# A change to a kernel

A Trainium2 kernel in Tile for eight cores. Each change is traced through the code before it is run; then its result is given, and at the end why.

## The inputs

From the reference program:

~~~python
D_MODEL = 1024
BATCH = 1
SEQ = 1024
DEPTH = 1
N_ATT_HEADS = 4
ATT_DK = 64
ATT_DV = 2 * ATT_DK
ATT_QK_W = N_ATT_HEADS * 2 * ATT_DK
ATT_V_W = N_ATT_HEADS * ATT_DV
Q_BLOCK = 128
CHUNK = 128
SGU_GROUPS = 4
SGU_GROUP_DIM = 128
SGU_W = SGU_GROUPS * SGU_GROUP_DIM
IN_W = 2 * ATT_QK_W + ATT_V_W + 2 * SGU_W
BRANCH_W = ATT_V_W + SGU_W
N_EXPERTS = 16
CAP_FACTOR = 2
D_FF_EXPERT = 2048
EPS = 1e-6
kernel_name = "hybrid_diffattn_sgu_ec_moe_encoder"
_drawn_inputs = setup_float32
def setup_float32(seed: int = 0) -> dict:
    key = jax.random.key(0)
    ks = jax.random.split(key, 24)
    f32 = jnp.float32
    L, D = DEPTH, D_MODEL
    nrm = lambda k, shape, scale: jax.random.normal(k, shape, f32) * scale
    return {
        "x": jax.random.normal(ks[0], (BATCH, SEQ, D), f32),
        "norm_mix_g": 1.0 + nrm(ks[1], (L, D), 0.02),
        "w_in": nrm(ks[2], (L, D, IN_W), D ** -0.5),
        "w_gate": nrm(ks[3], (L, D, 2 * D), D ** -0.5),
        "b_gate": nrm(ks[4], (L, 2 * D), 0.02),
        "lam_q1": nrm(ks[5], (L, ATT_DK), 0.1),
        "lam_k1": nrm(ks[6], (L, ATT_DK), 0.1),
        "lam_q2": nrm(ks[7], (L, ATT_DK), 0.1),
        "lam_k2": nrm(ks[8], (L, ATT_DK), 0.1),
        "subln_g": 1.0 + nrm(ks[9], (L, ATT_DV), 0.02),
        "sgu_ln_g": 1.0 + nrm(ks[10], (L, SGU_W), 0.02),
        "sgu_ln_b": nrm(ks[11], (L, SGU_W), 0.02),
        "sgu_w": nrm(ks[12], (L, SGU_GROUPS, CHUNK, CHUNK), CHUNK ** -0.5),
        "sgu_b": 1.0 + nrm(ks[13], (L, SGU_GROUPS, CHUNK), 0.02),
        "w_branch": nrm(ks[14], (L, BRANCH_W, D), (BRANCH_W // 2) ** -0.5),
        "w_out": nrm(ks[15], (L, D, D), D ** -0.5),
        "norm_ffn_g": 1.0 + nrm(ks[16], (L, D), 0.02),
        "w_router": nrm(ks[17], (L, D, N_EXPERTS), D ** -0.5),
        "w_e_gate": nrm(ks[18], (L, N_EXPERTS, D, D_FF_EXPERT), D ** -0.5),
        "w_e_up": nrm(ks[19], (L, N_EXPERTS, D, D_FF_EXPERT), D ** -0.5),
        "w_e_down": nrm(ks[20], (L, N_EXPERTS, D_FF_EXPERT, D), D_FF_EXPERT ** -0.5),
        "final_norm_g": 1.0 + nrm(ks[21], (D,), 0.02),
    }
def setup_float32(seed=0):
    import zlib
    import numpy as np
    out = dict(_drawn_inputs(seed))
    spreads = {}
    factors = {'b_gate': 8.0,
     'lam_q1': 8.0,
     'lam_k2': 3.091,
     'subln_g': 5.011,
     'sgu_ln_g': 6.726,
     'sgu_ln_b': 7.367,
     'sgu_b': 7.644,
     'norm_ffn_g': 4.49,
     'final_norm_g': 2.749}
    for name, (base, spread) in spreads.items():
        noise = np.random.default_rng([zlib.crc32(name.encode()), seed]).standard_normal(out[name].shape)
        drawn = base * np.exp(spread * noise) if base else spread * noise
        out[name] = __import__('jax').numpy.asarray(drawn.astype(out[name].dtype))
    for name, factor in factors.items():
        out[name] = (out[name] * factor).astype(out[name].dtype)
    return out
def setup_inputs():
    return {k: jnp.asarray(v).astype(jnp.bfloat16) for k, v in setup_float32(0).items()}
~~~

## The kernel

This version passes the check below.

~~~python
import numpy as np
import concourse.bass as bass
import concourse.tile as tile
from concourse import mybir
BF = mybir.dt.bfloat16
F16 = mybir.dt.float16
F32 = mybir.dt.float32
I32 = mybir.dt.int32
ACT = mybir.ActivationFunctionType
ALU = mybir.AluOpType
AX = mybir.AxisListType
G8 = [list(range(8))]
EPS = 1e-6
ALL = ("core_a", "core_b", "hbm")
def input_shard_spec():
    return {
        "x": (None, ALL, None),
        "w_e_gate": (None, ALL, None, None),
        "w_e_up": (None, ALL, None, None),
        "w_e_down": (None, ALL, None, None),
        "final_norm_g": (ALL,),
    }
def core_tables():
    pos = np.arange(1024, dtype=np.float32)
    r = np.arange(128, dtype=np.float32)
    aug = np.zeros((8, 3, 5, 1024), np.float16)
    bd = np.zeros((8, 128, 128), np.float16)
    for c in range(8):
        s = 2.0 ** (-2.0 * (c // 2 + 1))
        aug[c, 1, 0:2], aug[c, 2, 0:2] = -s * pos, 1.0
        aug[c, 0, 2:5] = 1.0
        aug[c, 1, 2], aug[c, 2, 2] = 1.0, s * pos
        aug[c, 1, 3], aug[c, 2, 3] = -1.0, -s * pos
        bd[c] = -s * np.abs(r[:, None] - r[None, :])
    return aug, bd
def sync_dep(tc, later, earlier):
    tc.add_manual_dep(
        later.ins, earlier.ins.name,
        mybir.DependencyInfo(mybir.DependencyClass.Sync, mybir.DependencyReason.DATA),
        reason="pace",
    )
def kernel(tc, ins, outs):
    nc = tc.nc
    out = outs[0]
    V, S, P, T = nc.vector, nc.scalar, nc.gpsimd, nc.tensor
    aug_np, bd_np = core_tables()
    augd = nc.inline_tensor(aug_np, name="augtab")
    bdd = nc.inline_tensor(bd_np, name="bdtab")
    cst = np.zeros((128, 1152 + 8), np.float16)
    cst[:, 0:128] = np.eye(128)
    cst[:, 128:1152] = np.arange(1024)[None, :]
    cst[:, 1152:1160] = np.arange(8)[None, :] * 128
    cstd = nc.inline_tensor(cst, name="csttab")
    colt = np.zeros((128, 8, 2), np.float16)
    colt[:, :, 0] = np.arange(128)[:, None]
    colt[:, :, 1] = 128 * np.arange(8)[None, :]
    coltd = nc.inline_tensor(colt, name="colttab")
    selt = np.zeros((6, 2, 128), np.float16)
    selt[0:3, 0], selt[3:6, 1] = 1.0, 1.0
    seld = nc.inline_tensor(selt, name="seltab")
    trid = nc.inline_tensor(np.triu(np.ones((128, 128), np.float16), 1), name="tritab")
    RING = 22
    ctx = []
    def pool(**kw):
        p = tc.tile_pool(**kw)
        ctx.append(p)
        return p.__enter__()
    cp = pool(name="const", bufs=1)
    wp = pool(name="wring", bufs=RING)
    sp = pool(name="scratch", bufs=1)
    ps_cm = tc.tile_pool(name="psum", bufs=1, space=bass.MemoryType.PSUM)
    psum = [ps_cm.__enter__()]
    def bank(shape, dt=F32, name="bk", tag="sm"):
        n = {"sm": 1, "av": 1, "s2": 2, "s1": 2, "big": 2}[tag]
        return psum[0].tile(shape, dt, name=name, tag=tag, bufs=n)
    rot = ["sm", "av", "s2", "s2"]
    rotc = [0]
    def sm(shape, dt=F32, name="smt", tag=None):
        if tag is None:
            tag = rot[rotc[0] % len(rot)]
            rotc[0] += 1
        return bank(shape, dt, name, tag)
    def big(shape, dt=F32, name="bigt"):
        return bank(shape, dt, name, "big")
    loads = []
    def wload(src, shape):
        t = wp.tile([128, 2048], BF, name="wchunk", tag="w")
        a, b = shape
        v = t[:].rearrange("p (a b) -> p a b", a=a)
        i = nc.sync.dma_start(out=v, in_=src)
        lag = 2 if len(loads) < 46 else 3
        if len(loads) >= lag:
            sync_dep(tc, i, loads[-lag])
        loads.append(i)
        return v
    ms = tc.manual_schedule()
    ms.__enter__()
    S.preload_act_table_set("natural_log_exp_and_others")
    xt = cp.tile([128, 1024], BF, name="xt")
    nc.sync.dma_start(out=xt[:], in_=ins["x"][0])
    cf = cp.tile([128, 256], F16, name="cf")
    S.dma_start(out=cf[:], in_=cstd[:, 0:256])
    vec = cp.tile([8, 128], BF, name="vec")
    S.dma_start(out=vec[:], in_=ins["norm_mix_g"].rearrange("o (k p) -> (o k) p", p=128))
    vecb = cp.tile([25, 128], BF, name="vecb")
    wz = cp.tile([128, 512], BF, name="wz")
    V.memset(wz[:], 0.0)
    epsc = cp.tile([128, 1], F32, name="epsc")
    V.memset(epsc[:], EPS)
    pid = nc.gpsimd.partition_id()
    id16 = cf[:, 0:128]
    iota128 = cf[:, 128:256]
    win = ins["w_in"][0]
    def colchunk(w, c0):
        return wload(w[:, c0:c0 + 256].rearrange("(k p) f -> p k f", p=128), (8, 256))
    wq = [colchunk(win, 256 * i) for i in range(4)]
    dp_cm = tc.tile_pool(name="dense", bufs=1)
    dp = dp_cm.__enter__()
    aug = dp.tile([128, 5, 1024], F16, name="aug")
    V.memset(aug[64:128, :, :], 0.0)
    vaug = dp.tile([128, 8, 132], F16, name="vaug")
    V.memset(vaug[:, :, 128:132], 1.0)
    qa1, qa2, kL, kR, kD = (aug[:, i, :] for i in range(5))
    bdiag = dp.tile([128, 128], F16, name="bdiag")
    P.dma_start(out=aug[64:67, :, :], in_=augd[bass.ds(pid, 1)].rearrange("o r v f -> (o r) v f"))
    P.dma_start(out=bdiag[:], in_=bdd[bass.ds(pid, 1)].rearrange("o p f -> (o p) f"))
    def late_loads():
        lamv = dp.tile([128, 4, 64], BF, name="lamv")
        for i, n in enumerate(["lam_q1", "lam_k1", "lam_q2", "lam_k2"]):
            nc.sync.dma_start(out=lamv[:, i, :], in_=ins[n][0, :].partition_broadcast(128))
        wr = cp.tile([128, 8, 16], BF, name="wr")
        nc.sync.dma_start(out=wr[:], in_=ins["w_router"][0].rearrange("(k p) e -> p k e", p=128))
        sel = cp.tile([6, 2, 128], F16, name="sel")
        nc.sync.dma_start(out=sel[:], in_=seld[:, :, :])
        tri = cp.tile([128, 128], F16, name="tri")
        nc.sync.dma_start(out=tri[:], in_=trid[:, :])
        colb0 = cp.tile([128, 8, 2], F16, name="colb0")
        nc.sync.dma_start(out=colb0[:], in_=coltd[:, :, :])
        return lamv, wr, sel, tri, colb0
    wus = [colchunk(win, 1536 + 256 * i) for i in range(4)]
    wq += [colchunk(win, 1024 + 256 * i) for i in range(2)]
    slg = dp.tile([128, 512], BF, name="slg")
    slb = dp.tile([128, 512], BF, name="slb")
    sbb = dp.tile([128, 512], BF, name="sbb")
    sw = dp.tile([128, 4, 128], BF, name="sw")
    nc.sync.dma_start(out=slg[:], in_=ins["sgu_ln_g"][0, :].partition_broadcast(128))
    nc.sync.dma_start(out=slb[:], in_=ins["sgu_ln_b"][0, :].partition_broadcast(128))
    nc.sync.dma_start(out=sw[:], in_=ins["sgu_w"][0].rearrange("g t s -> t g s"))
    nc.sync.dma_start(out=sbb[:], in_=ins["sgu_b"][0].rearrange("g t -> (g t)").partition_broadcast(128))
    P.dma_start(out=vecb[0:16, :], in_=ins["b_gate"].rearrange("o (k p) -> (o k) p", p=128))
    P.dma_start(out=vecb[16:24, :], in_=ins["norm_ffn_g"].rearrange("o (k p) -> (o k) p", p=128))
    P.dma_start(out=vecb[24:25, :], in_=ins["subln_g"][:, :])
    wg = [colchunk(ins["w_gate"][0], 256 * i) for i in range(8)]
    lamv, wr, sel, tri, colb0 = late_loads()
    wb = [colchunk(ins["w_branch"][0], 256 * i) for i in range(4)]
    wo = []
    for h in range(2):
        for c in range(2):
            wo.append(wload(ins["w_out"][0][512 * c:512 * c + 512, 512 * h:512 * h + 512].rearrange("(k p) f -> p k f", p=128), (4, 512)))
    iota1k = cp.tile([128, 1024], F16, name="iota1k")
    nc.sync.dma_start(out=iota1k[:], in_=cstd[:, 128:1152])
    gfb = cp.tile([128, 1024], BF, name="gfb")
    nc.sync.dma_start(out=gfb[:], in_=ins["norm_ffn_g"][0, :].partition_broadcast(128))
    glb = cp.tile([128, 128], BF, name="glb")
    nc.sync.dma_start(out=glb[:], in_=ins["final_norm_g"][:].partition_broadcast(128))
    def expert_loads(e):
        g, u, d = [], [], []
        for j in range(8):
            g.append(colchunk(ins["w_e_gate"][0, e], 256 * j))
            u.append(colchunk(ins["w_e_up"][0, e], 256 * j))
        for h in range(2):
            for j in range(4):
                d.append(wload(ins["w_e_down"][0, e][512 * j:512 * j + 512, 512 * h:512 * h + 512].rearrange("(k p) f -> p k f", p=128), (4, 512)))
        return g, u, d
    idb = cp.tile([128, 128], BF, name="idb")
    V.tensor_copy(idb[:], id16)
    idf = cp.tile([128, 128], F32, name="idf")
    V.tensor_copy(idf[:], id16)
    junk = cp.tile([128, 1024], F32, name="junk")
    ss = cp.tile([128, 1], F32, name="ss")
    S.activation(junk[:], xt[:], ACT.Square, accum_out=ss[:])
    rstd = cp.tile([128, 1], F32, name="rstd")
    def rsqrt_act(dst, src, n):
        S.activation(dst, src, ACT.Ln, bias=epsc[:], scale=1.0 / n)
        S.activation(dst, dst, ACT.Exp, scale=-0.5)
    rsqrt_act(rstd[:], ss[:], 1024.0)
    def rsqrt(dst, src, n):
        m = list(dst.shape)
        y, xh, t = (sp.tile(m, F32, name="rq%d" % i, tag="rq%d" % i, bufs=2) for i in range(3))
        V.tensor_scalar(xh[:], src, 1.0 / n, EPS, ALU.mult, ALU.add)
        V.tensor_scalar(y[:].bitcast(I32), xh[:].bitcast(I32), 1, None, ALU.arith_shift_right)
        V.tensor_scalar(y[:].bitcast(I32), y[:].bitcast(I32), -1, 0x5F3759DF, ALU.mult, ALU.add)
        V.tensor_scalar(xh[:], xh[:], -0.5, None, ALU.mult)
        for it in range(2):
            if m[1] == 1:
                V.scalar_tensor_tensor(t[:], y[:], xh[:], y[:], ALU.mult, ALU.mult)
            else:
                V.tensor_tensor(t[:], y[:], y[:], ALU.mult)
                V.tensor_tensor(t[:], t[:], xh[:], ALU.mult)
            V.scalar_tensor_tensor(dst if it == 1 else y[:], t[:], 1.5, y[:], ALU.add, ALU.mult)
    def warm(n, tag="s1"):
        wt = bank([128, 512], F32, "wt", tag)
        for _ in range(n):
            T.matmul(wt[:], wz[:, 0:128], wz[:], start=True, stop=True)
    warm(10)
    vcol = cp.tile([128, 33], F32, name="vcol")
    vps = sm([128, 8], BF, name="vps", tag="av")
    T.transpose(vps[:], vec[:], idb[0:8, 0:8])
    V.tensor_copy(vcol[:, 0:8], vps[:])
    xpt = []
    for h in range(2):
        xps = sm([128, 4, 128], BF, name="xps", tag="s2")
        for k in range(4):
            T.transpose(xps[:, k, :], xt[:, 512 * h + 128 * k:512 * h + 128 * k + 128], idb[:])
        xpt.append(xps)
    rbp = sm([128, 128], name="rbp", tag="sm")
    T.matmul(rbp[:], rstd[:].broadcast_to([128, 128]), idf[:], start=True, stop=True)
    RB = dp.tile([128, 128], F32, name="RB")
    V.tensor_copy(RB[:], rbp[:])
    hT = dp.tile([128, 8, 128], F16, name="hT")
    for k in range(8):
        V.scalar_tensor_tensor(hT[:, k, :], xpt[k // 4][:, k % 4, :], vcol[:, k:k + 1], RB[:], ALU.mult, ALU.mult)
    def projT(w2, tag=None):
        pt = sm([128, 4, 128], name="projT", tag=tag)
        for c in range(4):
            for k in range(8):
                T.matmul(pt[:, c, :], w2[c // 2][:, k, 128 * (c % 2):128 * (c % 2) + 128], hT[:, k, :], start=k == 0, stop=k == 7)
        return pt
    def projN(w2):
        pt = sm([128, 512], name="projN")
        for c in range(2):
            for k in range(8):
                T.matmul(pt[:, 256 * c:256 * c + 256], hT[:, k, :], w2[c][:, k, :], start=k == 0, stop=k == 7)
        return pt
    qs = dp.tile([64, 8, 128], F16, name="qs")
    ks = dp.tile([64, 8, 128], F16, name="ks")
    vs = dp.tile([128, 8, 128], F16, name="vs")
    pq = projT(wq[0:2])
    for c in range(2):
        S.activation(qs[:, c::2, :], pq[64 * c:64 * c + 64], ACT.Copy, scale=0.125)
    pk = projT(wq[2:4])
    for c in range(2):
        V.tensor_copy(ks[:, c::2, :], pk[64 * c:64 * c + 64])
    with tc.collective(replica_groups=G8, shared_outs=[qa1[0:64, :], kL[0:64, :]], sems=1) as cc:
        (r,) = cc.sems
        n = cc.remote_dma_broadcast_einops(qa1[0:64, :].rearrange("p (r f) -> p r f", r=8), qs[:], remote_sem=r, rearrange="R p S f -> S p R f")
        n += cc.remote_dma_broadcast_einops(kL[0:64, :].rearrange("p (r f) -> p r f", r=8), ks[:], remote_sem=r, rearrange="R p S f -> S p R f")
        cc.wait_inc(r, n, acquire=[qa1[0:64, :], kL[0:64, :]])
    pu = projT(wus[0:2])
    uT = dp.tile([128, 512], F32, name="uT")
    S.activation(uT[:], pu[:].rearrange("p c t -> p (c t)"), ACT.Gelu)
    pss = projN(wus[2:4])
    sg = dp.tile([128, 512], F32, name="sg")
    S.activation(sg[:], pss[:], ACT.Gelu)
    S.preload_act_table_set("exp_and_others")
    sguT = dp.tile([128, 4, 128], F16, name="sguT")
    def v_stage():
        pv = projN(wq[4:6])
        S.activation(vs[:, 0::2, :], pv[:].rearrange("p (h f) -> p h f", h=4), ACT.Copy)
        V.tensor_copy(vs[:, 1::2, :], vs[:, 0::2, :])
        with tc.collective(replica_groups=G8, shared_outs=[vaug[:, :, 0:128]], sems=1) as cc:
            (r,) = cc.sems
            n = cc.remote_dma_broadcast_einops(vaug[:, :, 0:128], vs[:], remote_sem=r, rearrange="R p S f -> S p R f")
            cc.wait_inc(r, n, acquire=[vaug[:, :, 0:128]])
    snt = dp.tile([128, 512], F16, name="sn")
    swT = dp.tile([128, 4, 128], BF, name="swT")
    st6 = dp.tile([128, 6], F32, name="st6")
    mv = dp.tile([128, 2], F32, name="mv")
    srs = dp.tile([128, 1], F32, name="srs")
    def sgu_a():
        V.bn_stats(st6[:], sg[:])
        V.bn_aggr(mv[:], st6[:])
        yield
        y, xh, t = (dp.tile([128, 1], F32, name="sq%d" % i) for i in range(3))
        V.tensor_scalar(xh[:], mv[:, 1:2], EPS, None, ALU.add)
        V.tensor_scalar(y[:].bitcast(I32), xh[:].bitcast(I32), 1, None, ALU.arith_shift_right)
        yield
        V.tensor_scalar(y[:].bitcast(I32), y[:].bitcast(I32), -1, 0x5F3759DF, ALU.mult, ALU.add)
        V.tensor_scalar(xh[:], xh[:], -0.5, None, ALU.mult)
        yield
        for it in range(2):
            V.scalar_tensor_tensor(t[:], y[:], xh[:], y[:], ALU.mult, ALU.mult)
            yield
            V.scalar_tensor_tensor(srs[:] if it else y[:], t[:], 1.5, y[:], ALU.add, ALU.mult)
            yield
        V.tensor_scalar(sg[:], sg[:], mv[:, 0:1], srs[:], ALU.subtract, ALU.mult)
        yield
        V.tensor_tensor(sg[:], sg[:], slg[:], ALU.mult)
        yield
        V.tensor_tensor(snt[:], sg[:], slb[:], ALU.add)
        while True:
            yield
    def sgu_b():
        swp = sm([128, 4, 128], BF, name="swp", tag="sm")
        for g in range(4):
            T.transpose(swp[:, g, :], sw[:, g, :], idb[:])
        S.activation(swT[:], swp[:], ACT.Copy)
    def sgu_c():
        zps = sm([128, 4, 128], name="zps", tag="sm")
        for g in range(4):
            T.matmul(zps[:, g, :], snt[:, 128 * g:128 * g + 128], swT[:, g, :], start=True, stop=True)
        zb = dp.tile([128, 512], F32, name="zb")
        V.tensor_tensor(zb[:], zps[:].rearrange("p g t -> p (g t)"), sbb[:], ALU.add)
        V.tensor_tensor(sguT[:].rearrange("p g t -> p (g t)"), zb[:], uT[:], ALU.mult)
    tg = dp.tile([128, 16, 128], F32, name="tg")
    def gate_pe(gi, tag="sm"):
        return gi, projT(wg[2 * gi:2 * gi + 2], tag=tag)
    def gate_act(gp):
        gi, pg = gp
        for c in range(4):
            m = 4 * gi + c
            S.activation(tg[:, m, :], pg[:, c, :], ACT.Tanh, bias=bgh[:, m:m + 1], scale=0.5)
    V.tensor_copy(qa2[0:64, :], qa1[0:64, :])
    V.tensor_copy(kD[0:64, :], kL[0:64, :])
    V.tensor_copy(kR[0:64, :], kL[0:64, :])
    oall = dp.tile([128, 8, 128], F32, name="oall")
    negm = dp.tile([128, 8], F16, name="negm")
    rden = dp.tile([128, 8], F32, name="rden")
    s1t, s2t, pTt = {}, {}, {}
    def att_a(j):
        s1 = s1t[j] = bank([128, 1024], F32, "s1", "s1")
        a, b = 128 * j, 128 * j + 128
        for c0 in (0, 512):
            lo, hi = c0, min(c0 + 512, a)
            if lo < hi:
                T.matmul(s1[:, lo:hi], qa1[:, a:b], kL[:, lo:hi], start=True, stop=True)
            lo, hi = max(c0, b), c0 + 512
            if lo < hi:
                T.matmul(s1[:, lo:hi], qa1[:, a:b], kR[:, lo:hi], start=True, stop=True)
            if c0 <= a < c0 + 512:
                T.matmul(s1[:, a:b], qa1[:, a:b], kD[:, a:b], start=True, stop=False)
                T.matmul(s1[:, a:b], id16, bdiag[:], start=False, stop=True)
        V.tensor_reduce(negm[:, j:j + 1], s1[:], axis=AX.X, op=ALU.max, negate=True)
    def att_m(j):
        s2t[j] = sm([128, 4, 128], name="s2", tag="s2")
        mr = s2t[j][64:65, 0, :]
        T.matmul(mr, negm[:, j:j + 1], id16, start=True, stop=True)
        S.activation(qa2[64:65, 128 * j:128 * j + 128], mr, ACT.Copy)
    def att_b(j):
        a, b = 128 * j, 128 * j + 128
        pT = pTt[j] = dp.tile([128, 8, 128], F16, name="pT", tag="pT", bufs=4)
        for h in range(2):
            s2 = s2t[j] if h == 0 else sm([128, 4, 128], name="s2", tag="s2")
            for kt in range(4 * h, 4 * h + 4):
                kk = slice(128 * kt, 128 * kt + 128)
                kv = kL if kt < j else (kR if kt > j else kD)
                T.matmul(s2[:, kt % 4, :], kv[:, kk], qa2[:, a:b], start=True, stop=kt != j)
                if kt == j:
                    T.matmul(s2[:, kt % 4, :], id16, bdiag[:], start=False, stop=True)
            S.activation(pT[:, 4 * h:4 * h + 4, :], s2[:], ACT.Exp)
    def att_c(j, tag="av"):
        av = sm([128, 132], name="avt", tag=tag)
        for kt in range(8):
            T.matmul(av[:, 0:129], pTt[j][:, kt, :], vaug[:, kt, 0:129], start=kt == 0, stop=kt == 7)
        V.reciprocal(rden[:, j:j + 1], av[:, 128:129])
        V.tensor_scalar(oall[:, j, :], av[:, 0:128], rden[:, j:j + 1], None, ALU.mult)
    bgh = cp.tile([128, 16], F32, name="bgh")
    subg = cp.tile([128, 1], F32, name="subg")
    def vecb_cols():
        vpb = sm([128, 26], BF, name="vpb", tag="sm")
        T.transpose(vpb[:, 0:25], vecb[:], idb[0:25, 0:25])
        V.tensor_copy(vcol[:, 8:33], vpb[:, 0:25])
        V.tensor_scalar(bgh[:], vcol[:, 8:24], 0.5, None, ALU.mult)
        V.tensor_scalar(subg[:], vcol[:, 32:33], 1.0 - 0.2, None, ALU.mult)
    nlam = dp.tile([128, 1], F32, name="nlam")
    wrf = cp.tile([128, 8, 16], F32, name="wrf")
    gq = []
    def lam_a():
        lj = dp.tile([128, 2, 64], F32, name="lj")
        V.tensor_tensor(lj[:], lamv[:, 0::2, :], lamv[:, 1::2, :], ALU.mult)
        l2 = dp.tile([128, 2], F32, name="l2")
        V.tensor_reduce(l2[:], lj[:], axis=AX.X, op=ALU.add)
        le = dp.tile([128, 2], F32, name="le")
        S.activation(le[:], l2[:], ACT.Exp)
        return le
    fill = {1: [sgu_b], 2: [vecb_cols], 3: [lambda: gq.append(gate_pe(0))], 5: [lambda: gq.append(gate_pe(1))], 7: [sgu_c]}
    LAG = 3
    sgen = sgu_a()
    att_a(0)
    next(sgen)
    att_a(1)
    next(sgen)
    for j in range(8):
        att_m(j)
        if j < 6:
            att_a(j + 2)
            next(sgen)
        att_b(j)
        if j == 0:
            v_stage()
        if gq:
            gate_act(gq.pop())
        if j >= LAG:
            att_c(j - LAG)
            next(sgen)
        for f in fill.get(j, []):
            f()
    att_c(5, "sm")
    att_c(6, "av")
    att_c(7, "sm")
    le = lam_a()
    V.scalar_tensor_tensor(nlam[:], le[:, 1:2], -0.2, le[:, 0:1], ALU.add, ALU.subtract)
    V.tensor_tensor(wrf[:], wr[:], vcol[:, 24:32].unsqueeze(2).broadcast_to([128, 8, 16]), ALU.mult)
    orecv = dp.tile([128, 8, 128], F32, name="orecv")
    with tc.collective(replica_groups=G8, shared_outs=[orecv[:]], sems=1) as cc:
        (r,) = cc.sems
        n = cc.remote_dma_broadcast_einops(orecv[:], oall[:], remote_sem=r, rearrange="R p S f -> S p R f")
        cc.wait_inc(r, n, acquire=[orecv[:]])
    g2 = gate_pe(2, "s2")
    gate_act(g2)
    g3 = gate_pe(3, "s2")
    gate_act(g3)
    msg = dp.tile([128, 8, 128], F32, name="msg")
    pysg = []
    for h in range(2):
        py = sm([128, 4, 128], name="py", tag=("sm", "av")[h])
        for c in range(4):
            w = wb[2 * h + c // 2]
            for k in range(4):
                T.matmul(py[:, c, :], w[:, 4 + k, 128 * (c % 2):128 * (c % 2) + 128], sguT[:, k, :], start=k == 0, stop=k == 3)
        pysg.append(py)
    warm(8)
    at = dp.tile([128, 4, 128], F32, name="at")
    V.scalar_tensor_tensor(at[:], orecv[:, 1::2, :], nlam[:], orecv[:, 0::2, :], ALU.mult, ALU.add)
    ass = dp.tile([128, 4], F32, name="ass")
    asj = dp.tile([128, 2, 128], F32, name="asj")
    for h in range(4):
        V.scalar_tensor_tensor(asj[:, 1, :], at[:, h, :], 1.0, at[:, h, :], ALU.mult, ALU.mult, accum_out=ass[:, h:h + 1])
    rsqrt(ass[:], ass[:], 128.0)
    at16 = dp.tile([128, 4, 128], F16, name="at16")
    V.tensor_tensor(at16[:], at[:], ass[:].unsqueeze(2).broadcast_to([128, 4, 128]), ALU.mult)
    for h in range(2):
        V.scalar_tensor_tensor(msg[:, 4 * h:4 * h + 4, :], tg[:, 8 + 4 * h:12 + 4 * h, :], 1.0, pysg[h][:], ALU.add, ALU.mult)
    atp = sm([128, 4, 128], F16, name="atp", tag="s2")
    for h in range(4):
        T.transpose(atp[:, h, :], at16[:, h, :], id16)
    attT = dp.tile([128, 4, 128], F16, name="attT")
    S.activation(attT[:], atp[:], ACT.Copy, scale=subg[:])
    mixT = dp.tile([128, 8, 128], F16, name="mixT")
    pys = []
    for h in range(2):
        py = sm([128, 4, 128], name="py", tag="s2")
        for c in range(4):
            w = wb[2 * h + c // 2]
            for k in range(4):
                T.matmul(py[:, c, :], w[:, k, 128 * (c % 2):128 * (c % 2) + 128], attT[:, k, :], start=k == 0, stop=k == 3)
        ya = dp.tile([128, 4, 128], F32, name="ya", tag="ya", bufs=2)
        V.scalar_tensor_tensor(ya[:], tg[:, 4 * h:4 * h + 4, :], 1.0, py[:], ALU.add, ALU.mult)
        V.tensor_tensor(mixT[:, 4 * h:4 * h + 4, :], ya[:], msg[:, 4 * h:4 * h + 4, :], ALU.add)
    x2 = cp.tile([128, 1024], F32, name="x2")
    ssq = dp.tile([128, 2], F32, name="ssq")
    x2T = dp.tile([128, 8, 128], F32, name="x2T")
    x2g = dp.tile([128, 1024], F32, name="x2g")
    h2b = cp.tile([128, 1024], BF, name="h2b")
    pos = [sm([128, 512], name="po", tag="s2"), sm([128, 512], name="po", tag="sm")]
    for kk in range(2):
        for h in range(2):
            for k in range(4 * kk, 4 * kk + 4):
                T.matmul(pos[h][:], mixT[:, k, :], wo[2 * h + kk][:, k % 4, :], start=k == 0, stop=k == 7)
    for h in range(2):
        hs = slice(512 * h, 512 * h + 512)
        V.scalar_tensor_tensor(x2[:, hs], pos[h][:], 0.5, xt[:, hs], ALU.mult, ALU.add)
        P.tensor_tensor(x2g[:, hs], x2[:, hs], gfb[:, hs], ALU.mult)
    lp = sm([128, 16], name="lp", tag="av")
    for h in range(2):
        hs = slice(512 * h, 512 * h + 512)
        S.activation(junk[:, hs], x2[:, hs], ACT.Square, accum_out=ssq[:, h:h + 1])
        xp = sm([128, 4, 128], name="xp", tag="s2")
        for k in range(4):
            T.transpose(xp[:, k, :], x2[:, 512 * h + 128 * k:512 * h + 128 * k + 128], idf[:])
        if h == 0:
            S.activation(x2T[:, 0:4, :], xp[:], ACT.Copy)
        else:
            V.tensor_copy(x2T[:, 4:8, :], xp[:])
    for k in range(8):
        T.matmul(lp[:], x2T[:, k, :], wrf[:, k, :], start=k == 0, stop=k == 7)
    warm(6)
    rs2 = cp.tile([128, 1], F32, name="rs2")
    V.tensor_tensor(rs2[:], ssq[:, 0:1], ssq[:, 1:2], ALU.add)
    rsqrt(rs2[:], rs2[:], 1024.0)
    nmx = dp.tile([128, 1], F32, name="nmx")
    V.tensor_reduce(nmx[:], lp[:], axis=AX.X, op=ALU.max, negate=True)
    V.tensor_tensor(nmx[:], nmx[:], rs2[:], ALU.mult)
    ex = dp.tile([128, 16], F32, name="ex")
    exs = dp.tile([128, 1], F32, name="exs")
    S.activation(ex[:], lp[:], ACT.Exp, bias=nmx[:], scale=rs2[:], accum_out=exs[:])
    rex = dp.tile([128, 1], F32, name="rex")
    V.reciprocal(rex[:], exs[:])
    aff = cp.tile([128, 16, 4], F32, name="aff")
    V.tensor_scalar(aff[:, :, 0], ex[:], rex[:], 1e-30, ALU.mult, ALU.max)
    ai = aff[:].bitcast(I32)
    V.tensor_scalar(ai[:, :, 1], ai[:, :, 0], 3, 1, ALU.bitwise_or, ALU.bitwise_xor)
    pcs = dp.tile([128, 16, 3], BF, name="pcs")
    res = dp.tile([128, 16], F32, name="res")
    V.tensor_copy(pcs[:, :, 0], aff[:, :, 1])
    V.tensor_tensor(res[:], aff[:, :, 1], pcs[:, :, 0], ALU.subtract)
    V.tensor_copy(pcs[:, :, 1], res[:])
    V.tensor_tensor(pcs[:, :, 2], res[:], pcs[:, :, 1], ALU.subtract)
    apT = sm([48, 128], BF, name="apT", tag="sm")
    T.transpose(apT[:], pcs[:].rearrange("p e f -> p (e f)"), idb[:])
    warm(4)
    affT = cp.tile([48, 128], BF, name="affT")
    V.tensor_scalar(ai[:, :, 3], ai[:, :, 1], 1, None, ALU.bitwise_or)
    V.tensor_scalar(ai[:, :, 2], ai[:, :, 1], 3, None, ALU.bitwise_xor)
    V.tensor_copy(affT[:], apT[:])
    S.activation(h2b[:], x2g[:], ACT.Copy, scale=rs2[:])
    affc = cp.tile([128, 8, 2, 4], F32, name="affc")
    affr = cp.tile([6, 8, 128], BF, name="affr")
    dp_cm.__exit__(None, None, None)
    ps_cm.__exit__(None, None, None)
    ps2_cm = tc.tile_pool(name="psum2", bufs=1, space=bass.MemoryType.PSUM, reuse_waits="tile")
    psum[0] = ps2_cm.__enter__()
    fp_cm = tc.tile_pool(name="ffn", bufs=1, reuse_waits="tile")
    fp = fp_cm.__enter__()
    h2all = fp.tile([128, 8, 1024], BF, name="h2all", tag="hx")
    x2r = fp.tile([128, 8, 128], F32, name="x2r")
    with tc.collective(replica_groups=G8, shared_outs=[affc[:], affr[:], h2all[:], x2r[:]], sems=3) as cc:
        r0, r1, r2 = cc.sems
        n0 = cc.remote_dma_broadcast_einops(affr[:], affT[:], remote_sem=r0, rearrange="R (S e) t -> S e R t")
        n0 += cc.remote_dma_broadcast_einops(affc[:], aff[:].rearrange("p (s e) f -> p s e f", s=8), remote_sem=r0, rearrange="R p S e f -> S p R e f")
        n1 = cc.remote_dma_broadcast_einops(h2all[:], h2b[:], remote_sem=r1, repeat="R p f -> S p R f")
        n2 = cc.remote_dma_broadcast_einops(x2r[:], x2[:].rearrange("p (s f) -> p s f", s=8), remote_sem=r2, rearrange="R p S f -> S p R f")
        cc.wait_inc(r0, n0, acquire=[affc[:], affr[:]])
        cc.wait_inc(r1, n1, acquire=[h2all[:]])
        cc.wait_inc(r2, n2, acquire=[x2r[:]])
    idx = cp.tile([128, 2], F32, name="idx")
    gval = cp.tile([128, 2], F32, name="gval")
    NA = 5
    st = {}
    one = fp.tile([128, 1], BF, name="one")
    V.memset(one[:], 1.0)
    def rank_pe(e):
        for bn in ("bp", "bd"):
          bp = st[e, bn] = big([128, 1024], name=bn)
          for h in range(2):
            T.matmul(bp[:, 512 * h:512 * h + 512], sel[:, e, :], affr[:].rearrange("p r t -> p (r t)")[:, 512 * h:512 * h + 512], start=True, stop=True)
    def rank_act(e):
        bp = st[e, "bp"]
        cnt = st[e, "cnt"] = fp.tile([128, 8, 2], F32, name="cnt", tag="cnt", bufs=2)
        V.memset(cnt[:], 0.0)
        cj = fp.tile([128, 1024], BF, name="cj", tag="cj")
        for j in range(NA):
            c = 128 * j
            if j:
                S.activation(cj[:, 0:c], bp[:, 0:c], ACT.Sign, bias=affc[:, j, e, 2:3], scale=-1.0, accum_out=cnt[:, j, 0:1])
            S.activation(cj[:, c:], bp[:, c:], ACT.Sign, bias=affc[:, j, e, 3:4], scale=-1.0, accum_out=cnt[:, j, 1:2])
    def rank_tie(e):
        bp = st[e, "bd"]
        eq = fp.tile([128, 8, 128], BF, name="eq", tag="eq")
        V.tensor_tensor(eq[:], bp[:].rearrange("p (j t) -> p j t", j=8), affc[:, :, e, 1].unsqueeze(2).broadcast_to([128, 8, 128]), ALU.is_equal)
        V.tensor_tensor(eq[:], eq[:], tri[:].unsqueeze(1).broadcast_to([128, 8, 128]), ALU.mult)
        st[e, "eq"] = eq
    def tie_pe(e):
        tp = sm([128, 8], name="tp")
        for j in range(8):
            T.matmul(tp[:, j:j + 1], st[e, "eq"][:, j, :], one[:], start=True, stop=True)
        st[e, "tj"] = tp
    def rank_cnt(e):
        bp, cnt, tj = st[e, "bd"], st[e, "cnt"], st[e, "tj"]
        dj = fp.tile([128, 1024], BF, name="dj", tag="dj")
        for j in range(NA, 8):
            c = 128 * j
            V.tensor_scalar(dj[:, 0:c], bp[:, 0:c], affc[:, j, e, 2:3], 0.0, ALU.is_gt, ALU.add, accum_out=cnt[:, j, 0:1])
            V.tensor_scalar(dj[:, c:], bp[:, c:], affc[:, j, e, 3:4], 0.0, ALU.is_gt, ALU.add, accum_out=cnt[:, j, 1:2])
        rk = fp.tile([128, 8], F32, name="rk", tag="rk", bufs=2)
        V.tensor_tensor(rk[:], cnt[:, :, 0], cnt[:, :, 1], ALU.add)
        V.tensor_scalar(rk[:, 0:NA], rk[:, 0:NA], -0.5, 512.0, ALU.mult, ALU.add)
        V.tensor_tensor(rk[:], rk[:], tj[:], ALU.add)
        Pm = st[e, "Pm"] = fp.tile([128, 8, 128], BF, name="Pm", tag="Pm", bufs=2)
        for j in range(8):
            V.tensor_scalar(Pm[:, j, :], iota128, rk[:, j:j + 1], None, ALU.is_equal)
    def cols(e):
        ce = st[e, "ce"] = fp.tile([128, 8, 4], BF, name="ce", tag="ce", bufs=2)
        P.tensor_copy(ce[:, :, 2:4], colb0[:])
        P.tensor_copy(ce[:, :, 0], affc[:, :, e, 0])
        alo = fp.tile([128, 8], F32, name="alo", tag="alo", bufs=2)
        P.tensor_tensor(alo[:], affc[:, :, e, 0], ce[:, :, 0], ALU.subtract)
        P.tensor_copy(ce[:, :, 1], alo[:])
    def gather(e):
        Pm, ce = st[e, "Pm"], st[e, "ce"]
        xsT = st[e, "xsT"] = fp.tile([128, 8, 128], BF, name="xsT", tag="xsT", bufs=2)
        for h in range(2):
            gp = sm([128, 4, 128], name="gp")
            for d in range(4):
                dd = 4 * h + d
                for j in range(8):
                    T.matmul(gp[:, d, :], h2all[:, j, 128 * dd:128 * dd + 128], Pm[:, j, :], start=j == 0, stop=j == 7)
            V.tensor_copy(xsT[:, 4 * h:4 * h + 4, :], gp[:])
        ip = sm([128, 4], name="ip")
        for j in range(8):
            T.matmul(ip[:], Pm[:, j, :], ce[:, j, :], start=j == 0, stop=j == 7)
        ips = fp.tile([128, 4], F32, name="ips", tag="ips", bufs=2)
        V.tensor_copy(ips[:], ip[:])
        V.tensor_tensor(gval[:, e:e + 1], ips[:, 0:1], ips[:, 1:2], ALU.add)
        V.tensor_tensor(idx[:, e:e + 1], ips[:, 2:3], ips[:, 3:4], ALU.add)
    W = {e: expert_loads(e) for e in range(2)}
    idxa = cp.tile([128, 8, 2], F32, name="idxa")
    x3s = fp.tile([128, 8, 128], BF, name="x3s")
    def gateup(e, f4):
        wge, wue, _ = W[e]
        if f4 == 0:
            st[e, "hid"] = fp.tile([128, 16, 128], BF, name="hid", tag="hid", bufs=2)
        pa = sm([128, 4, 128], name="pa")
        pb = sm([128, 4, 128], name="pb")
        for dst, w in ((pa, wge), (pb, wue)):
            for c in range(4):
                wc = w[2 * f4 + c // 2]
                for k in range(8):
                    T.matmul(dst[:, c, :], wc[:, k, 128 * (c % 2):128 * (c % 2) + 128], st[e, "xsT"][:, k, :], start=k == 0, stop=k == 7)
        sa = fp.tile([128, 4, 128], F32, name="sa", tag="sa", bufs=2)
        S.activation(sa[:], pa[:], ACT.Silu)
        V.tensor_tensor(st[e, "hid"][:, 4 * f4:4 * f4 + 4, :], sa[:], pb[:], ALU.mult)
    def down(e):
        wde = W[e][2]
        ysb = fp.tile([128, 8, 128], BF, name="ysb", tag="ysb", bufs=2)
        for h in range(2):
            pd = sm([128, 512], name="pd")
            for f in range(16):
                T.matmul(pd[:], st[e, "hid"][:, f, :], wde[4 * h + f // 4][:, f % 4, :], start=f == 0, stop=f == 15)
            S.activation(ysb[:, 4 * h:4 * h + 4, :].rearrange("p a b -> p (a b)"), pd[:], ACT.Copy, scale=gval[:, e:e + 1])
        yr = st[e, "yr"] = fp.tile([128, 8, 128], BF, name="yr", tag="yr", bufs=2)
        with tc.collective(replica_groups=G8, shared_outs=[yr[:]], sems=1) as cc:
            (r,) = cc.sems
            n = cc.remote_dma_broadcast_einops(yr[:], ysb[:], remote_sem=r, rearrange="R p S f -> S p R f")
            cc.wait_inc(r, n, acquire=[yr[:]])
    def onehot(e, rng):
        if (e, "PT") not in st:
            st[e, "PT"] = fp.tile([128, 8, 1024], BF, name="PT", tag="PT")
        for rr in rng:
            V.tensor_scalar(st[e, "PT"][:, rr, :], iota1k[:], idxa[:, rr, e:e + 1], None, ALU.is_equal)
    def combine(e):
        comb = big([128, 8, 128], name="comb")
        for i in range(8):
            for rr in range(8):
                T.matmul(comb[:, i, :], st[e, "PT"][:, rr, 128 * i:128 * i + 128], st[e, "yr"][:, rr, :], start=rr == 0, stop=rr == 7)
        V.tensor_tensor(x2r[:] if e == 0 else x3s[:], comb[:], x2r[:], ALU.add)
    cols(0)
    cols(1)
    rank_pe(0)
    rank_act(0)
    rank_tie(0)
    warm(6, "sm")
    tie_pe(0)
    warm(8, "s2")
    rank_cnt(0)
    rank_pe(1)
    rank_act(1)
    gather(0)
    rank_tie(1)
    gateup(0, 0)
    tie_pe(1)
    rank_cnt(1)
    gateup(0, 1)
    gateup(0, 2)
    gather(1)
    with tc.collective(replica_groups=G8, shared_outs=[idxa[:]], sems=1) as cc:
        (r,) = cc.sems
        n = cc.remote_dma_broadcast_einops(idxa[:], idx[:], remote_sem=r, repeat="R p f -> S p R f")
        cc.wait_inc(r, n, acquire=[idxa[:]])
    for f4 in range(3, 4):
        gateup(0, f4)
        onehot(0, range(0, 4))
        if f4 > 1:
            onehot(0, range(4 * f4 - 8, 4 * f4 - 4))
    down(0)
    gateup(1, 0)
    gateup(1, 1)
    combine(0)
    gateup(1, 2)
    onehot(1, range(0, 4))
    gateup(1, 3)
    onehot(1, range(4, 8))
    down(1)
    S.preload_act_table_set("natural_log_exp_and_others")
    x3f = fp.tile([128, 8, 128], F32, name="x3f")
    ssp = fp.tile([128, 8], F32, name="ssp")
    ssr = fp.tile([128, 4, 8, 2], F32, name="ssr")
    x3 = fp.tile([128, 4, 8, 2, 128], BF, name="x3", tag="hx")
    sqj = fp.tile([128, 128], F32, name="sqj")
    for p in range(4):
        cb = sm([128, 2, 128], name="cb")
        for i in range(2):
            for rr in range(8):
                q = 256 * p + 128 * i
                T.matmul(cb[:, i, :], st[1, "PT"][:, rr, q:q + 128], st[1, "yr"][:, rr, :], start=rr == 0, stop=rr == 7)
        pp = slice(2 * p, 2 * p + 2)
        V.tensor_tensor(x3f[:, pp, :], cb[:], x2r[:, pp, :], ALU.add)
        for i in range(2):
            S.activation(sqj[:], x3f[:, 2 * p + i, :], ACT.Square, accum_out=ssp[:, 2 * p + i:2 * p + i + 1])
        V.tensor_tensor(x3s[:, pp, :], x3f[:, pp, :], glb[:].unsqueeze(1).broadcast_to([128, 2, 128]), ALU.mult)
    with tc.collective(replica_groups=G8, shared_outs=[x3[:], ssr[:]], sems=4) as cc:
        rs = list(cc.sems)
        ns = []
        for p in range(4):
            pp = slice(2 * p, 2 * p + 2)
            n = cc.remote_dma_broadcast_einops(ssr[:, p], ssp[:, pp], remote_sem=rs[p], repeat="R p i -> S p R i")
            n += cc.remote_dma_broadcast_einops(x3[:, p], x3s[:, pp, :], remote_sem=rs[p], repeat="R p i f -> S p R i f")
            ns.append(n)
        for p in range(4):
            cc.wait_inc(rs[p], ns[p], acquire=[x3[:, p], ssr[:, p]])
    fss = fp.tile([128, 8], F32, name="fss")
    for p in range(4):
        pp = slice(2 * p, 2 * p + 2)
        V.tensor_reduce(fss[:, pp], ssr[:, p].rearrange("p r i -> p i r"), axis=AX.X, op=ALU.add)
        rsqrt_act(fss[:, pp], fss[:, pp], 1024.0)
        oi = fp.tile([128, 2, 1024], BF, name="oi", tag="oi", bufs=3)
        for i in range(2):
            V.tensor_scalar(oi[:, i, :].rearrange("p (r f) -> p r f", r=8), x3[:, p, :, i, :], fss[:, 2 * p + i:2 * p + i + 1], None, ALU.mult)
        nc.sync.dma_start(out=out[0, 256 * p:256 * p + 256, :].rearrange("(i p) d -> p i d", p=128), in_=oi[:])
    ms.__exit__(None, None, None)
    fp_cm.__exit__(None, None, None)
    ps2_cm.__exit__(None, None, None)
    for p in reversed(ctx):
        p.__exit__(None, None, None)
~~~

## The check

Each version is built for the chip and then run in the instruction-level simulator with its race detector on. The run must end, and the outputs must be finite and agree with the reference within bounds. A version can fail by a data race, a semaphore race, a deadlock, NaN or inf, wrong values, a read of memory that it has not written, or a refusal by the build. The simulator fills memory that was never written with NaN and refuses most reads of bytes that still belong to an earlier tile. Tile gives a tile its slot at its first write; tiles of one tag take their slots in the order in which the code first writes them, while other ready work may be reordered; a deadlock over slots is found when the kernel is built.

## Change 1, to the kernel above

~~~diff
--- before.py
+++ after.py
@@ -202,24 +202,18 @@
         wt = bank([128, 512], F32, "wt", tag)
         for _ in range(n):
             T.matmul(wt[:], wz[:, 0:128], wz[:], start=True, stop=True)
-    warm(10)
+    warm(7)
     vcol = cp.tile([128, 33], F32, name="vcol")
     vps = sm([128, 8], BF, name="vps", tag="av")
     T.transpose(vps[:], vec[:], idb[0:8, 0:8])
     V.tensor_copy(vcol[:, 0:8], vps[:])
-    xpt = []
+    hT = dp.tile([128, 8, 128], F16, name="hT")
     for h in range(2):
         xps = sm([128, 4, 128], BF, name="xps", tag="s2")
         for k in range(4):
             T.transpose(xps[:, k, :], xt[:, 512 * h + 128 * k:512 * h + 128 * k + 128], idb[:])
-        xpt.append(xps)
-    rbp = sm([128, 128], name="rbp", tag="sm")
-    T.matmul(rbp[:], rstd[:].broadcast_to([128, 128]), idf[:], start=True, stop=True)
+        V.tensor_tensor(hT[:, 4 * h:4 * h + 4, :], xps[:], vcol[:, 4 * h:4 * h + 4].unsqueeze(2).broadcast_to([128, 4, 128]), ALU.mult)
     RB = dp.tile([128, 128], F32, name="RB")
-    V.tensor_copy(RB[:], rbp[:])
-    hT = dp.tile([128, 8, 128], F16, name="hT")
-    for k in range(8):
-        V.scalar_tensor_tensor(hT[:, k, :], xpt[k // 4][:, k % 4, :], vcol[:, k:k + 1], RB[:], ALU.mult, ALU.mult)
     def projT(w2, tag=None):
         pt = sm([128, 4, 128], name="projT", tag=tag)
         for c in range(4):
@@ -235,12 +229,15 @@
     qs = dp.tile([64, 8, 128], F16, name="qs")
     ks = dp.tile([64, 8, 128], F16, name="ks")
     vs = dp.tile([128, 8, 128], F16, name="vs")
-    pq = projT(wq[0:2])
-    for c in range(2):
-        S.activation(qs[:, c::2, :], pq[64 * c:64 * c + 64], ACT.Copy, scale=0.125)
-    pk = projT(wq[2:4])
-    for c in range(2):
-        V.tensor_copy(ks[:, c::2, :], pk[64 * c:64 * c + 64])
+    pq = projT(wq[0:2], "sm")
+    rbp = bank([128, 128], F32, "rbp", "s1")
+    T.matmul(rbp[:], rstd[:].broadcast_to([128, 128]), idf[:], start=True, stop=True)
+    S.activation(RB[:], rbp[:], ACT.Copy)
+    pk = projT(wq[2:4], "av")
+    for dst, pt, sc in ((qs, pq, 0.125), (ks, pk, 1.0)):
+        for c in range(2):
+            rb = RB[64 * c:64 * c + 64, :].unsqueeze(1).broadcast_to([64, 4, 128])
+            V.scalar_tensor_tensor(dst[:, c::2, :], pt[64 * c:64 * c + 64], sc, rb, ALU.mult, ALU.mult)
     with tc.collective(replica_groups=G8, shared_outs=[qa1[0:64, :], kL[0:64, :]], sems=1) as cc:
         (r,) = cc.sems
         n = cc.remote_dma_broadcast_einops(qa1[0:64, :].rearrange("p (r f) -> p r f", r=8), qs[:], remote_sem=r, rearrange="R p S f -> S p R f")
@@ -248,15 +245,17 @@
         cc.wait_inc(r, n, acquire=[qa1[0:64, :], kL[0:64, :]])
     pu = projT(wus[0:2])
     uT = dp.tile([128, 512], F32, name="uT")
-    S.activation(uT[:], pu[:].rearrange("p c t -> p (c t)"), ACT.Gelu)
+    uz = dp.tile([128, 4, 128], F32, name="uz")
+    V.tensor_tensor(uz[:], pu[:], RB[:].unsqueeze(1).broadcast_to([128, 4, 128]), ALU.mult)
+    S.activation(uT[:], uz[:].rearrange("p c t -> p (c t)"), ACT.Gelu)
     pss = projN(wus[2:4])
     sg = dp.tile([128, 512], F32, name="sg")
-    S.activation(sg[:], pss[:], ACT.Gelu)
+    S.activation(sg[:], pss[:], ACT.Gelu, scale=rstd[:])
     S.preload_act_table_set("exp_and_others")
     sguT = dp.tile([128, 4, 128], F16, name="sguT")
     def v_stage():
         pv = projN(wq[4:6])
-        S.activation(vs[:, 0::2, :], pv[:].rearrange("p (h f) -> p h f", h=4), ACT.Copy)
+        S.activation(vs[:, 0::2, :], pv[:].rearrange("p (h f) -> p h f", h=4), ACT.Copy, scale=rstd[:])
         V.tensor_copy(vs[:, 1::2, :], vs[:, 0::2, :])
         with tc.collective(replica_groups=G8, shared_outs=[vaug[:, :, 0:128]], sems=1) as cc:
             (r,) = cc.sems
@@ -304,12 +303,15 @@
         V.tensor_tensor(sguT[:].rearrange("p g t -> p (g t)"), zb[:], uT[:], ALU.mult)
     tg = dp.tile([128, 16, 128], F32, name="tg")
     def gate_pe(gi, tag="sm"):
-        return gi, projT(wg[2 * gi:2 * gi + 2], tag=tag)
-    def gate_act(gp):
-        gi, pg = gp
-        for c in range(4):
+        pg = projT(wg[2 * gi:2 * gi + 2], tag=tag)
+        gz = dp.tile([128, 4, 128], F32, name="gz", tag="gz", bufs=2)
+        V.tensor_tensor(gz[:], pg[:], RB[:].unsqueeze(1).broadcast_to([128, 4, 128]), ALU.mult)
+        return gi, gz
+    def gate_act(gp, cs=range(4)):
+        gi, gz = gp
+        for c in cs:
             m = 4 * gi + c
-            S.activation(tg[:, m, :], pg[:, c, :], ACT.Tanh, bias=bgh[:, m:m + 1], scale=0.5)
+            S.activation(tg[:, m, :], gz[:, c, :], ACT.Tanh, bias=bgh[:, m:m + 1], scale=0.5)
     V.tensor_copy(qa2[0:64, :], qa1[0:64, :])
     V.tensor_copy(kD[0:64, :], kL[0:64, :])
     V.tensor_copy(kR[0:64, :], kL[0:64, :])
@@ -373,13 +375,17 @@
         le = dp.tile([128, 2], F32, name="le")
         S.activation(le[:], l2[:], ACT.Exp)
         return le
-    fill = {1: [sgu_b], 2: [vecb_cols], 3: [lambda: gq.append(gate_pe(0))], 5: [lambda: gq.append(gate_pe(1))], 7: [sgu_c]}
+    def gate_fill(gi):
+        g = gate_pe(gi)
+        gq.extend([(g, (0, 1)), (g, (2, 3))])
+    fill = {1: [sgu_b], 2: [vecb_cols], 3: [lambda: gate_fill(0)], 5: [lambda: gate_fill(1)], 6: [sgu_c]}
     LAG = 3
     sgen = sgu_a()
     att_a(0)
     next(sgen)
     att_a(1)
     next(sgen)
+    cq = {3: [0], 4: [1, 2], 5: [3], 6: [4], 7: [5, 6, 7]}
     for j in range(8):
         att_m(j)
         if j < 6:
@@ -389,15 +395,12 @@
         if j == 0:
             v_stage()
         if gq:
-            gate_act(gq.pop())
-        if j >= LAG:
-            att_c(j - LAG)
+            gate_act(*gq.pop(0))
+        for c in cq.get(j, []):
+            att_c(c, "sm" if c == 6 else "av")
             next(sgen)
         for f in fill.get(j, []):
             f()
-    att_c(5, "sm")
-    att_c(6, "av")
-    att_c(7, "sm")
     le = lam_a()
     V.scalar_tensor_tensor(nlam[:], le[:, 1:2], -0.2, le[:, 0:1], ALU.add, ALU.subtract)
     V.tensor_tensor(wrf[:], wr[:], vcol[:, 24:32].unsqueeze(2).broadcast_to([128, 8, 16]), ALU.mult)
@@ -410,6 +413,7 @@
     gate_act(g2)
     g3 = gate_pe(3, "s2")
     gate_act(g3)
+    S.preload_act_table_set("natural_log_exp_and_others")
     msg = dp.tile([128, 8, 128], F32, name="msg")
     pysg = []
     for h in range(2):
@@ -426,7 +430,7 @@
     asj = dp.tile([128, 2, 128], F32, name="asj")
     for h in range(4):
         V.scalar_tensor_tensor(asj[:, 1, :], at[:, h, :], 1.0, at[:, h, :], ALU.mult, ALU.mult, accum_out=ass[:, h:h + 1])
-    rsqrt(ass[:], ass[:], 128.0)
+    rsqrt_act(ass[:], ass[:], 128.0)
     at16 = dp.tile([128, 4, 128], F16, name="at16")
     V.tensor_tensor(at16[:], at[:], ass[:].unsqueeze(2).broadcast_to([128, 4, 128]), ALU.mult)
     for h in range(2):
@@ -567,8 +571,9 @@
         V.tensor_scalar(rk[:, 0:NA], rk[:, 0:NA], -0.5, 512.0, ALU.mult, ALU.add)
         V.tensor_tensor(rk[:], rk[:], tj[:], ALU.add)
         Pm = st[e, "Pm"] = fp.tile([128, 8, 128], BF, name="Pm", tag="Pm", bufs=2)
-        for j in range(8):
-            V.tensor_scalar(Pm[:, j, :], iota128, rk[:, j:j + 1], None, ALU.is_equal)
+        rk16 = fp.tile([128, 8], F16, name="rk16", tag="rk16", bufs=2)
+        V.tensor_copy(rk16[:], rk[:])
+        V.tensor_tensor(Pm[:], iota128.unsqueeze(1).broadcast_to([128, 8, 128]), rk16[:].unsqueeze(2).broadcast_to([128, 8, 128]), ALU.is_equal)
     def cols(e):
         ce = st[e, "ce"] = fp.tile([128, 8, 4], BF, name="ce", tag="ce", bufs=2)
         P.tensor_copy(ce[:, :, 2:4], colb0[:])
~~~

### Trace

1. Hunks in order.
   - `warm(7)` replaces `warm(10)`, tag `s1`.
   - `hT` becomes transposed x times `vcol`, with no `RB`. `rbp` moves after `pq`, into tag `s1`.
   - `pq` takes `sm` and `pk` takes `av`. `qs` and `ks` are formed on VectorE with `RB`.
   - `uz` is new (2 KiB). Gelu of `pss` and the copy of `pv` take `scale=rstd[:]`.
   - `gate_pe` writes `gz` (tag `gz`, bufs 2). `gate_act` takes a column list.
   - `gate_fill` queues halves, `sgu_c` moves to trip 6, and `cq` replaces the `LAG` rule and the tail `att_c` calls.
   - A table preload follows `gate_act(g3)`, and `ass` uses `rsqrt_act`.
   - `Pm` is built by one `tensor_tensor` against `rk16`.

2. Is the deferred normalisation the same arithmetic everywhere? `T.matmul(rbp[:], rstd[:].broadcast_to([128, 128]), idf[:]...)` gives rbp[p,t] = sum over k of rstd[k]·I[k,t] = rstd[t] on every partition. `projT` output is [feature, c, token], so multiplying by `RB` over the last axis is right. `projN` output is [token, feature], so the per-partition `scale=rstd[:]` is right. The consumers of `hT` are as follows.
   - `pq` and `pk` are scaled in the `scalar_tensor_tensor` loop.
   - `pu` is scaled through `uz`, before Gelu.
   - `pss` is scaled inside the ACTIVATE, before its function.
   - `pv` is scaled in its Copy.
   - All four gates are scaled in `gate_pe`, before the bias and the 0.5.
   No consumer misses the factor, and none takes it twice. The stored value is x·g, of order a few units, so fp16 holds it.

3. Are the new VectorE operands legal? For c=1, in0 is `pt[64:128]` in PSUM, in1 is `RB[64:128]` in SBUF, and the output starts at partition 0. Shapes are [64,4,128] on all three, since `dst[:, c::2, :]` takes four of eight. There is one PSUM input and one SBUF tensor input. The Trainium skill's vector page ties the hang to two SBUF inputs starting in different quadrants; that pair does not exist here. `hT` has `xps` in PSUM and `vcol` in SBUF; `uz` and `gz` have one PSUM input and `RB`. Outputs are in SBUF, so the PSUM write-width rule is not engaged.

4. Who writes `RB` before its first read? `S.activation(RB[:], rbp[:], ACT.Copy)` stands after the `rbp` matmul and before the `qs` loop. `rstd` comes from `rsqrt_act` much earlier. `vcol[:, 0:8]` is copied before the `hT` products. Tile adds the cross-engine waits for these edges.

5. Do PSUM slots still turn over? `s1` has two slots: `warm` takes slot 0, `rbp` slot 1, `att_a(0)` slot 0 and `att_a(1)` slot 1. Slot 1 is freed by the `RB` copy, which is earlier in program order. The rotation counter no longer moves for `pq` and `pk`, so `pu` gets `sm`, `pss` gets `av` and `pv` gets `s2`.
   - `pu` in `sm` waits for the readers of `pq`, which are written above it.
   - `pss` in `av` waits for the readers of `pk`, also above.
   - `pv` is the third `s2` tile of trip 0, after `s2t[0]` and the second half of `att_b(0)`. It waits for the first Exp, already issued. `att_m(1)` then takes the slot freed by the second Exp.
   Every wait points backwards, so no cycle forms here.

6. Can the attention loop lock over `pT`, with four buffers? `cq` runs att_c 0 in trip 3; 1 and 2 in trip 4; 3 in trip 5; 4 in trip 6; and 5, 6, 7 in trip 7. `pT(4)` needs att_c(0), from trip 3. `pT(5)` needs att_c(1) and `pT(6)` needs att_c(2), both from trip 4. `pT(7)` needs att_c(3), from trip 5. Each is released before the new `att_b` writes. att_c(7) follows `att_b(7)` in its own trip. The `av` tiles are serial with their readers immediately after them. Trip 7's att_c(6) in `sm` follows `zps`, which `zb` has read. All eight columns of `oall` are written before the broadcast.

7. Does `sgu_c` at trip 6 find `snt` written? `sgu_a` yields after the statistics, the shift, the two rescales, four loop halves, the subtract and the `slg` product, nine in all; the tenth `next` writes `snt`. Calls: two before the loop, one in each of trips 0 to 5, one for att_c in trip 3 and two in trip 4. After trip 4 that is 2+5+3 = 10. So `snt` is issued by the end of trip 4, two trips early. `swT` is from trip 1 and `uT` from before the loop.

8. Are all gate columns produced? Trip 3 queues (g0,(0,1)) and (g0,(2,3)); trips 4 and 5 pop them. Trip 5 then queues two for g1, popped in trips 6 and 7. `bgh` is written in trip 2. `gate_act(*gq.pop(0))` unpacks to `(gp, cs)`, as its signature asks. g2 and g3 reuse the two `gz` slots after g0 and g1 have been read. All 16 columns of `tg` are present before `msg` reads 8 to 15 and `ya` reads 0 to 7.

9. Is the new preload safe for the functions around it? Tanh for g3 precedes it on ScalarE's FIFO. The scalar page lists `natural_log_exp_and_others` as holding both exp and ln, which `rsqrt_act(ass...)` needs, and the back end loads a set for any activation lacking one. `epsc` is [128,1] EPS, giving exp(-0.5·ln(ass/128+eps)), the same function as before. Its stated error of up to 165 ULP for exp is far below the fp16 rounding of `at16`.

10. Does `rk16` lose a rank? `affc` column 1 ends in bits 10, column 2 in 01 and column 3 in 11, so no Sign sees zero. The 1024 signs sum to an even number, and -0.5·cnt+512 is an integer. Ranks stay near 0 to 1023, and fp16 is exact through 2048. `iota128` is fp16 0..127. The broadcasts give Pm[p,j,r] = (r == rk[p,j]), the old result. `rk16` is written by the copy directly above, and Tile orders that read-after-write on one engine.

11. Does the space hold? Dense tiles grow by 2048 for `uz` and 4096 for `gz`. The ring is 22·4096 = 90112, const about 24.5 kB, and dense about 84.3 kB before the change. That totals about 205.1 kB of about 212,800 bytes, leaving about 7.7 kB. The ffn phase gains only two 16-byte `rk16` buffers.

12. Weighing: no certain fault was met. The riskiest new access is the `RB` read in the `qs`/`ks` loop, from a `rbp` placed in an attention bank; it is closed by `S.activation(RB[:], rbp[:], ACT.Copy)` ahead of it. Next is the shifted rotation, closed by backward-only waits. A small residual remains in rounding that could flip a routing choice. The forecast is a pass.

Verdict before the run: it passes the check (chance of passing: 87 in 100).

### Result

The version passed the check.

## Why change 1 passed

A near version deadlocked:

~~~text
concourse.bass_interp.DeadlockException: Deadlock detected!
Tile rbp_286 (needed by I-287, InstMatmult from kernel.py::234) is waiting for a slot of tag 'sm' of pool 'psum' (bufs=1); all of that tag's slots are held by projT_253.
Tile wchunk_204 (needed by I-205, InstDMACopy from kernel.py::90) is waiting for a slot of tag 'w' of pool 'wring' (bufs=22); all of that tag's slots are held by wchunk_126, wchunk_128, wchunk_140, wchunk_142, wchunk_144, wchunk_146, wchunk_148, wchunk_150, wchunk_163, wchunk_165, wchunk_167, wchunk_169, wchunk_171, wchunk_173, wchunk_175, wchunk_177, wchunk_192, wchunk_194, wchunk_196, wchunk_198, wchunk_200, wchunk_202.
[cut]
~~~

From that version to this one:

~~~diff
--- before.py
+++ after.py
@@ -230,9 +230,9 @@
     ks = dp.tile([64, 8, 128], F16, name="ks")
     vs = dp.tile([128, 8, 128], F16, name="vs")
-    pq = projT(wq[0:2])
-    rbp = sm([128, 128], name="rbp", tag="sm")
+    pq = projT(wq[0:2], "sm")
+    rbp = bank([128, 128], F32, "rbp", "s1")
     T.matmul(rbp[:], rstd[:].broadcast_to([128, 128]), idf[:], start=True, stop=True)
     S.activation(RB[:], rbp[:], ACT.Copy)
-    pk = projT(wq[2:4])
+    pk = projT(wq[2:4], "av")
     for dst, pt, sc in ((qs, pq, 0.125), (ks, pk, 1.0)):
         for c in range(2):
~~~

The change makes `pq` wait for `RB`. Its only readers are now the `V.scalar_tensor_tensor(dst[:, c::2, :], ...)` lines, and they also read `RB`. `RB` comes from `rbp`, so `rbp` must get a PSUM slot while `pq` is still unread. `rbp = bank([128, 128], F32, "rbp", "s1")` provides one: `s1` has two slots, and of its earlier tiles only the finished `warm(7)` tile is there.

In the near version `pq = projT(wq[0:2])` drew the first entry of `rot`, `sm`, and `rbp` asked for `sm` too, which has one slot. The message says so: `rbp_286` waits for tag 'sm', held by `projT_253`. By the code that holder is `pq`, and the cycle is pq's release, RB, rbp, pq's slot. The `wchunk_204` line is likely a consequence: the stalled program frees no further ring slots.

The explicit `"sm"` and `"av"` give `pq` and `pk` the tags the rotation already gave, so the move of `rbp` to `s1` decides. They also leave the rotation two places back for `pu`, `pss` and `pv`, none of which the shown message names. The unchanged kernel also had `rbp` in `sm`, but wrote and copied it to `RB` before `pq` existed. The rule, a tile keeps its slot until its last access, here the last read of `pq`, fits the message and the code. Nothing was built from the near version, so no chip is reached.

The trace in hindsight. The forecast was right. Step 5 decided it: it put `warm` and `rbp` in the two `s1` slots, saw `rbp` released by the `RB` copy, and found `pu` waiting only on readers of `pq` above it. It never stated that `pq` holds the only `sm` slot until `RB` exists, and step 12 credits the copy line, though the near version has that copy too; the tag is what differs. The recount agrees: ten `next` calls by the end of trip 4, `pT` released in time for trips 4 to 7, and all gate halves popped. Step 11's total comes out near 205.3 kB with each tile padded to 32 bytes, within its "about". The pass settles step 12's doubt on routing flips for these inputs, in the simulator only.

To carry over. When a scaling is deferred past a matmul, check that the tile producing the scale does not need the single-buffer PSUM tag held by the product that waits for it.
